# A change to a kernel

A Trainium2 kernel in Tile for eight cores. Each change is traced through the code before it is run; then its result is given, and at the end why.

## The inputs

From the reference program:

~~~python
D_MODEL = 1024
BATCH = 1
SEQ = 512
DEPTH = 2
GRID_W = 64
CTX_LEN = 256
N_MIXERS = 2
N_A_LAYERS = (DEPTH + 1) // 2
N_B_LAYERS = DEPTH // 2
CHUNK = 64
EPS = 1e-6
N_MOD = 6
A_HEADS = 8
A_DK = D_MODEL // 16
A_DV = D_MODEL // 8
A_PROJ = 2 * A_HEADS * A_DK + 2 * A_HEADS * A_DV + 4 * A_HEADS
CONV_W = 5
B_HEADS = 8
B_DK = D_MODEL // B_HEADS
B_DV = D_MODEL // B_HEADS
B_PROJ = 2 * B_HEADS * B_DK + 2 * B_HEADS * B_DV
ROPE_BASE = 10000.0
N_EXPERTS = 16
EXPERT_FF = D_MODEL
CAPACITY_FACTOR = 2
kernel_name = "hybrid_mlstm_retention_ec_moe_diffusion"
_drawn_inputs = setup_float32
def setup_float32(seed: int = 0) -> dict:
    key = jax.random.key(0)
    ks = jax.random.split(key, 24)
    f32 = jnp.float32
    D = D_MODEL
    nqk = 2 * A_HEADS * A_DK
    nrm = lambda k, shape, s: jax.random.normal(k, shape, f32) * s
    fbase = jnp.linspace(3.0, 6.0, A_HEADS, dtype=f32)
    dbase = jnp.log(2.0 ** (5.0 + jnp.arange(B_HEADS, dtype=f32)) - 1.0)
    return {
        "x": nrm(ks[0], (BATCH, SEQ, D), 1.0),
        "c": nrm(ks[1], (BATCH, D), 1.0),
        "ctx": nrm(ks[2], (BATCH, CTX_LEN, D), 1.0),
        "c_ctx": nrm(ks[3], (D,), 1.0),
        "ada_w": nrm(ks[4], (DEPTH, D, N_MOD * D), 0.5 * D ** -0.5),
        "ada_b": nrm(ks[5], (DEPTH, N_MOD * D), 0.02),
        "norm_mix_g": 1.0 + nrm(ks[6], (DEPTH, D), 0.02),
        "norm_ffn_g": 1.0 + nrm(ks[7], (DEPTH, D), 0.02),
        "final_norm_g": 1.0 + nrm(ks[8], (D,), 0.02),
        "mlstm_w_in": nrm(ks[9], (N_A_LAYERS, D, A_PROJ), D ** -0.5),
        "mlstm_conv_w": nrm(ks[10], (N_A_LAYERS, CONV_W, nqk), CONV_W ** -0.5),
        "mlstm_conv_b": nrm(ks[11], (N_A_LAYERS, nqk), 0.02),
        "mlstm_igate_b": nrm(ks[12], (N_A_LAYERS, 2, A_HEADS), 0.1),
        "mlstm_fgate_b": fbase + nrm(ks[13], (N_A_LAYERS, 2, A_HEADS), 0.1),
        "mlstm_head_norm_g": 1.0 + nrm(ks[14], (N_A_LAYERS, A_HEADS * A_DV), 0.02),
        "mlstm_w_out": nrm(ks[15], (N_A_LAYERS, A_HEADS * A_DV, D), (A_HEADS * A_DV) ** -0.5),
        "ret_w_in": nrm(ks[16], (N_B_LAYERS, D, B_PROJ), D ** -0.5),
        "ret_decay_logit": dbase + nrm(ks[17], (N_B_LAYERS, 2, B_HEADS), 0.1),
        "ret_group_norm_g": 1.0 + nrm(ks[18], (N_B_LAYERS, B_HEADS * B_DV), 0.02),
        "ret_w_out": nrm(ks[19], (N_B_LAYERS, B_HEADS * B_DV, D), (B_HEADS * B_DV) ** -0.5),
        "moe_router": nrm(ks[20], (DEPTH, D, N_EXPERTS), D ** -0.5),
        "moe_w_gate": nrm(ks[21], (DEPTH, N_EXPERTS, D, EXPERT_FF), D ** -0.5),
        "moe_w_up": nrm(ks[22], (DEPTH, N_EXPERTS, D, EXPERT_FF), D ** -0.5),
        "moe_w_down": nrm(ks[23], (DEPTH, N_EXPERTS, EXPERT_FF, D), EXPERT_FF ** -0.5),
    }
def setup_float32(seed=0):
    import zlib
    import numpy as np
    out = dict(_drawn_inputs(seed))
    spreads = {}
    factors = {'norm_mix_g': 5.897,
     'norm_ffn_g': 6.104,
     'final_norm_g': 2.999,
     'mlstm_conv_b': 8.0,
     'mlstm_igate_b': 8.0,
     'mlstm_head_norm_g': 8.0,
     'ret_group_norm_g': 8.0}
    for name, (base, spread) in spreads.items():
        noise = np.random.default_rng([zlib.crc32(name.encode()), seed]).standard_normal(out[name].shape)
        drawn = base * np.exp(spread * noise) if base else spread * noise
        out[name] = __import__('jax').numpy.asarray(drawn.astype(out[name].dtype))
    for name, factor in factors.items():
        out[name] = (out[name] * factor).astype(out[name].dtype)
    return out
def setup_inputs():
    return {k: jnp.asarray(v).astype(jnp.bfloat16) for k, v in setup_float32(0).items()}
~~~

## The kernel

This version passes the check below. Parts that the changes do not touch are left out, as marked.

~~~python
import numpy as np
import concourse.bass as bass
from concourse import mybir
F16 = mybir.dt.float16
F32 = mybir.dt.float32
BF = mybir.dt.bfloat16
ALU = mybir.AluOpType
ACT = mybir.ActivationFunctionType
AX = mybir.AxisListType
GROUPS = [list(range(8))]
EPS = 1e-6
D = 1024
ALL = ("core_a", "core_b", "hbm")
def input_shard_spec():
    return {
        "moe_w_gate": (None, ALL, None, None),
        "moe_w_up": (None, ALL, None, None),
        "moe_w_down": (None, ALL, None, None),
    }
def _tables():
    p = np.arange(128)
    ident = np.eye(128, dtype=np.float32)
    ustrict = (p[:, None] < p[None, :]).astype(np.float32)
    ones = np.ones((128, 128), np.float32)
    perm = np.zeros((128, 128), np.float32)
    for d in range(128):
        if d % 64 < 32:
            perm[d + 32, d] = -1.0
        else:
            perm[d - 32, d] = 1.0
    i64 = (p[:, None] % 64 == np.arange(64)[None, :]).astype(np.float32)
    summ = np.zeros((128, 6, 96), np.float32)
    for a in range(6):
        summ[p, a, a * 16 + p % 16] = 1.0
    iota = np.broadcast_to(np.arange(64, dtype=np.float32) - 1000.0, (128, 64))
    n = np.arange(512)
    inv = 10000.0 ** (-np.arange(32) / 32.0)
    cs = np.zeros((128, 2, 512), np.float32)
    for d in range(128):
        pos = n // 64 if d < 64 else n % 64
        ang = pos * inv[d % 32]
        cs[d, 0], cs[d, 1] = np.cos(ang), np.sin(ang)
    h16 = np.concatenate(
        [ident, ustrict, ones, perm, i64, summ.reshape(128, 576), iota, cs.reshape(128, 1024)], axis=1
    ).astype(np.float16)
    anti = ident[:, ::-1]
    lst = np.zeros((128, 12), np.float32)
    nmask = np.full((128, 12), -1e30, np.float32)
    for d in range(2):
        for a in range(6):
            lst[6 * d + a, 6 * d + a + 1:6 * d + 6] = 1.0
            nmask[6 * d + a, 6 * d:6 * d + a] = 0.0
    causal = np.stack([np.where(p[:, None] <= p[None, :], 0.0, 30000.0), np.where(p[:, None] >= p[None, :], 0.0, 30000.0)], axis=1)
    h16 = np.concatenate([h16, causal.reshape(128, 256).astype(np.float16)], axis=1)
    f32 = np.concatenate([ident, anti, lst, nmask, ones], axis=1)
    return h16, f32.astype(np.float32)
def kernel(tc, ins, outs):
    nc = tc.nc
    from contextlib import ExitStack
    with ExitStack() as es:
        pool = es.enter_context(tc.sbuf_pool(name="main", bufs=1))
        wpool = es.enter_context(tc.sbuf_pool(name="wexp", bufs=5))
        pp = es.enter_context(tc.psum_pool(name="ps", bufs=1))
        dp = es.enter_context(tc.tile_pool(name="dr", bufs=1, space=bass.MemoryType.DRAM))
        with tc.manual_schedule(engines={mybir.EngineType.SP, mybir.EngineType.PE, mybir.EngineType.DVE, mybir.EngineType.Activation}):
            _body(tc, nc, ins, outs, pool, wpool, pp, dp)
def _body(tc, nc, ins, outs, pool, wpool, pp, dp):
    PE, V, A, G, SY = nc.tensor, nc.vector, nc.scalar, nc.gpsimd, nc.sync
    pid = nc.partition_id()
    cnt = [0]
    def sb(shape, dt, name, tag=None):
        return pool.tile(shape, dt, name=name, tag=tag or name)
    def bank(i, shape, dt=F32):
        cnt[0] += 1
        return pp.tile(shape, dt, name=f"ps{i}_{cnt[0]}", tag=f"b{i}")
    def mm(out, lhsT, rhs, start=True, stop=True):
        return PE.matmul(out, lhsT, rhs, start=start, stop=stop)
    def exchange(pairs):
        outs_ = [o for o, _, _ in pairs]
        with tc.collective(replica_groups=GROUPS, shared_outs=outs_, sems=len(pairs)) as cc:
            incs = []
            for s, (o, i, kw) in zip(cc.sems, pairs):
                incs.append(cc.remote_dma_broadcast_einops(o, i, remote_sem=s, **kw))
            for s, inc, (o, i, kw) in zip(cc.sems, incs, pairs):
                cc.wait_inc(s, inc, acquire=[o])
    h16_np, f32_np = _tables()
    t16 = nc.inline_tensor(h16_np, name="tab16")
    t32 = nc.inline_tensor(f32_np, name="tab32")
    A.preload_act_table_set("silu_and_others")
# ... lines 90 to 92 left out
    aw = [wpool.tile([128, 8, 768], BF, name=f"aw{i}", tag="w") for i in range(2)]
    awv = [ins["ada_w"][i].rearrange("(k p) n -> p k n", p=128) for i in range(2)]
    SY.dma_start(out=aw[0][:, :, 0:256], in_=awv[0][:, :, bass.ds(pid * 256, 256)])
    c32 = sb([128, f32_np.shape[1]], F32, "c32")
    A.dma_start(out=c32[:], in_=t32[:, :])
    abr = [sb([1, 768], BF, f"abr{i}") for i in range(2)]
    A.dma_start(out=abr[0][:, 0:256], in_=ins["ada_b"][0:1, bass.ds(pid * 256, 256)])
    grow = sb([16, 128], BF, "grow")
    A.dma_start(out=grow[:], in_=ins["norm_mix_g"].rearrange("a (k p) -> (a k) p", p=128))
    xraw = sb([128, 6, 1024], BF, "xraw", tag="X1")
    SY.dma_start(out=xraw[:, 0:2, :], in_=ins["ctx"][0].rearrange("(t p) d -> p t d", p=128))
    SY.dma_start(out=xraw[:, 2:4, :], in_=ins["x"][0, 0:256].rearrange("(t p) d -> p t d", p=128))
# ... lines 105 to 108 left out
    gb = sb([128, 4], BF, "gb")
    G.dma_start(out=gb[:, 0:2], in_=ins["mlstm_igate_b"][0, :, bass.ds(pid, 1)].rearrange("a b -> (a b)").partition_broadcast(128))
    G.dma_start(out=gb[:, 2:4], in_=ins["mlstm_fgate_b"][0, :, bass.ds(pid, 1)].rearrange("a b -> (a b)").partition_broadcast(128))
    cwb = sb([128, 5], BF, "cwb")
    G.dma_start(out=cwb[0:64, :], in_=ins["mlstm_conv_w"][0, :, bass.ds(pid * 64, 64)].rearrange("j m -> m j"))
    G.dma_start(out=cwb[64:128, :], in_=ins["mlstm_conv_w"][0, :, bass.ds(pid * 64 + 512, 64)].rearrange("j m -> m j"))
    cbb = sb([128, 1], BF, "cbb")
    G.dma_start(out=cbb[0:64, :], in_=ins["mlstm_conv_b"][0, bass.ds(pid * 64, 64)].unsqueeze(1))
    G.dma_start(out=cbb[64:128, :], in_=ins["mlstm_conv_b"][0, bass.ds(pid * 64 + 512, 64)].unsqueeze(1))
    gnb = sb([128, 2], BF, "gnb")
    G.dma_start(out=gnb[:, 0:1], in_=ins["mlstm_head_norm_g"][0, bass.ds(pid * 128, 128)].unsqueeze(1))
    G.dma_start(out=gnb[:, 1:2], in_=ins["ret_group_norm_g"][0, bass.ds(pid * 128, 128)].unsqueeze(1))
    dlg = sb([128, 2], BF, "dlg")
    G.dma_start(out=dlg[:], in_=ins["ret_decay_logit"][0, :, bass.ds(pid, 1)].rearrange("a b -> (a b)").partition_broadcast(128))
    rw = [sb([128, 8, 16], BF, f"rw{i}") for i in range(2)]
    off = [0]
    def cut16(n):
        o = off[0]
        off[0] += n
        return c16[:, o:o + n]
    c16 = sb([128, h16_np.shape[1]], F16, "c16")
    I16t, U16, ONE16, PERM, I64, SUMM, IOTA, CS, CAUS = [cut16(n) for n in (128, 128, 128, 128, 64, 576, 64, 1024, 256)]
    CAUS = CAUS.rearrange("p (c n) -> p c n", c=2)
    SUMM = SUMM.rearrange("p (a m) -> p a m", a=6)
    CS = CS.rearrange("p (c n) -> p c n", c=2)
    I32 = c32[:, 0:128]
    J32 = c32[:, 128:256]
    LST = c32[0:12, 256:268]
    NMASK = c32[0:12, 268:280]
    ONE32 = c32[:, 280:408]
    def load_expert(layer, which, e, p=None, tag="w", w=None, parts=(0, 1, 2, 3)):
        w = w if w is not None else (p or wpool).tile([128, 8, 1024], BF, name=f"we{layer}{which}{e}", tag=tag)
        src = ins["moe_w_" + which][layer, e].rearrange("(k p) n -> p k n", p=128)
        for q in parts:
            SY.dma_start(out=w[:, 2 * q:2 * q + 2, :], in_=src[:, 2 * q:2 * q + 2, :])
        return w
# ... lines 145 to 161 left out
    def warm_up(n, b=7):
        pw = bank(b, [128, 512])
        for _ in range(n):
            mm(pw[:], warm[:, 0:128], warm[:])
# ... lines 166 to 180 left out
    def gemv_cols(b, i, now=True):
        o = bank(b, [128, 2, 4])
        for c in range(2):
            sl = slice(c * 128, (c + 1) * 128)
            for k in range(8):
                mm(o[:, c, :], aw[i][:, k, sl], sc[:, k, :], start=(k == 0), stop=False)
            mm(o[:, c, :], abr[i][:, sl], ones14[:], start=False, stop=True)
        s_ = sb([128, 2, 2], F32, f"scol{i}")
        def reduce():
            V.tensor_reduce(s_[:], o[:].rearrange("p c (h v) -> p c v h", h=2), AX.X, ALU.add)
            return s_
        return reduce() if now else reduce
# ... lines 193 to 196 left out
    S1 = [sb([128, 8, 4], F32, f"S1{i}") for i in range(2)]
    exchange([(S1[0][:], s1[:].rearrange("p c v -> p (c v)"), dict(repeat="R p f -> S p R f"))])
    win = sb([128, 8, 388], BF, "win", tag="win")
    gcol = sb([128, 16], F32, "gcol")
    V.tensor_copy(gcol[:], pg[:])
    def columns(i):
        t = S1[i][:].rearrange("p r (c v) -> p (r c) v", c=2)
        Ac = sb([128, 8, 2], F32, f"Ac{i}")
        V.scalar_tensor_tensor(Ac[:], t[:, 8:16, :], 1.0, gcol[:, 8 * i:8 * i + 8].unsqueeze(2).to_broadcast([128, 8, 2]), ALU.add, ALU.mult)
        return Ac, t[:, 0:8, :]
# ... lines 207 to 213 left out
    def square_a(t):
        A.activation(junk[:], xraw[:, t, :], ACT.Square, accum_out=ssq[:, t:t + 1])
    def square_v(t):
        V.scalar_tensor_tensor(junk2[:], xraw[:, t, :], 1.0, xraw[:, t, :], ALU.mult, ALU.mult, accum_out=ssq[:, t:t + 1])
    def rstd_a(g):
        sl = slice(2 * g, 2 * g + 2)
        A.activation(lnv[:, sl], ssq[:, sl], ACT.Ln, bias=epst[:], scale=1.0 / D)
        A.activation(rstd[:, sl], lnv[:, sl], ACT.Exp, scale=-0.5)
    def diag_v(g):
        for t in (2 * g, 2 * g + 1):
            V.tensor_scalar(dg[:, t, :], I16, rstd[:, t:t + 1], None, ALU.mult)
# ... lines 225 to 243 left out
    V.tensor_copy(win[0:1, 0, 0:1], rstd[0:1, 0:1])
    SY.dma_start(out=win[:, :, 0:64], in_=wv[:, :, bass.ds(pid * 64, 64)])
    SY.dma_start(out=win[:, :, 64:128], in_=wv[:, :, bass.ds(pid * 64 + 512, 64)])
    SY.dma_start(out=win[:, :, 128:256], in_=wv[:, :, bass.ds(pid * 128 + 1024, 128)])
    SY.dma_start(out=win[:, :, 260:388], in_=wv[:, :, bass.ds(pid * 128 + 2048, 128)])
    SY.dma_start(out=c16[:], in_=t16[:, :])
    SY.dma_start(out=aw[0][:, :, 256:768], in_=awv[0][:, :, bass.ds(pid * 512 + 2048, 512)])
    SY.dma_start(out=abr[0][:, 256:768], in_=ins["ada_b"][0:1, bass.ds(pid * 512 + 2048, 512)])
    SY.dma_start(out=aw[1][:, :, 0:256], in_=awv[1][:, :, bass.ds(pid * 256, 256)])
    SY.dma_start(out=aw[1][:, :, 256:768], in_=awv[1][:, :, bass.ds(pid * 512 + 2048, 512)])
    SY.dma_start(out=abr[1][:, 0:256], in_=ins["ada_b"][1:2, bass.ds(pid * 256, 256)])
    SY.dma_start(out=abr[1][:, 256:768], in_=ins["ada_b"][1:2, bass.ds(pid * 512 + 2048, 512)])
    for i in range(2):
        SY.dma_start(out=rw[i][:], in_=ins["moe_router"][i].rearrange("(k p) n -> p k n", p=128))
# ... lines 258 to 261 left out
    for which, e in (("gate", 0), ("up", 0)):
        exp_w[0, which, e] = load_expert(0, which, e)
    SY.dma_start(out=xown[0:64, :], in_=ins["x"][0, bass.ds(pid * 64, 64), :])
    SY.dma_start(out=xown[64:96, :], in_=ins["ctx"][0, bass.ds(pid * 32, 32), :])
    SY.dma_start(out=gf[0][:], in_=ins["norm_ffn_g"][0].partition_broadcast(96))
    wout = sb([128, 8, 1024], BF, "wout", tag="wout")
# ... lines 268 to 280 left out
    for v in range(4):
        V.tensor_copy(win[:, :, 256 + v:257 + v], wga[:, :, bass.ds(pid + 8 * v, 1)])
    gb32 = sb([128, 4], F32, "gb32")
    V.tensor_copy(gb32[:], gb[:])
# ... lines 285 to 306 left out
    def group_V(g):
        pv = pvs[g] = bank(5 + g, [128, 2, 132])
        for t in range(2):
            for k in range(8):
                mm(pv[:, t, :], hT[:, k, (2 * g + t) * 128:(2 * g + t + 1) * 128], win[:, k, 128:260], start=(k == 0), stop=(k == 7))
    def group_gates(g):
        gv = pvs[g][:, :, 128:132].rearrange("p t (a d) -> p d t a", d=2)
        bv = gb32[:].rearrange("p (a d) -> p d a", d=2)
        d0 = gsb[:, :, 0, 2 * g:2 * g + 2].rearrange("p a s -> p s a")
        V.tensor_tensor(d0, gv[:, 0], bv[:, 0].unsqueeze(1).to_broadcast([128, 2, 2]), ALU.add)
        for t in range(2):
            V.tensor_tensor(gsb[:, :, 1, 6 + bpos[2 * g + t]], gv[:, 1, t], bv[:, 1], ALU.add)
    def group_v(g):
        V.tensor_copy(vt[:, 2 * g:2 * g + 2, 0:128], pvs[g][:, :, 0:128])
    def group_QK(g):
        o = pqk[g][:]
        for k in range(8):
            mm(o, win[:, k, 0:128], hT[:, k, 256 * g:256 * g + 256], start=(k == 0), stop=(k == 7))
        A.copy(pq[:, 2:258] if g == 0 else pq[:, 262 + 256 * (g - 1):518 + 256 * (g - 1)], o)
# ... lines 326 to 338 left out
    D2 = [dp.tile([2, 8, 512], F16, name=f"D2{i}") for i in range(2)]
    s2 = [sb([2, 512], F16, f"s2{i}") for i in range(2)]
    def gemv_rows(i, b):
        o2 = bank(b, [2, 512])
        for k in range(8):
            mm(o2[:], sc[:, k, 0:2], aw[i][:, k, 256:768], start=(k == 0), stop=False)
        mm(o2[:], ones14[:, 0:2], abr[i][:, 256:768], start=False, stop=True)
        return o2
# ... lines 347 to 379 left out
    def conv_c():
        for j in range(5):
            mm(pcc[:], dgc[:, j, :], pq[:, j:256 + j], start=(j == 0), stop=(j == 4))
    def conv_l():
        for j in range(5):
            mm(pcv[:], dgc[:, j, :], pq[:, 260 + j:772 + j], start=(j == 0), stop=(j == 4))
        for (c, p_) in ((slice(0, 256), pcc), (slice(256, 768), pcv)):
            for w in (1, 0):
                A.activation(qkT[:, w, c], p_[64 * w:64 * w + 64, :], ACT.Silu, bias=cb32[64 * w:64 * w + 64, :])
# ... lines 389 to 396 left out
    def o_gate(p_, c0, c1, k0):
        for k in range(k0, k0 + 4):
            mm(p_[:], win[:, k, 260:388], hT[:, k, c0:c1], start=(k == 0), stop=(k == 7))
    def o_tanh(p_, c0, c1):
        A.activation(so[:, c0:c1], p_[:], ACT.Tanh, scale=0.5)
# ... lines 402 to 438 left out
    def sq(d, t):
        return t if d == 0 else bpos[t]
# ... lines 441 to 444 left out
    AA = [sb([128, 6, 768], F16, f"AA{d}", tag=f"X{d+1}") for d in range(2)]
# ... lines 446 to 452 left out
    def mrows(d, part=2):
        ML, MC, MD = pm[d]
# ... lines 455 to 467 left out
    def direction(d, order, fill):
        ML, MC, MD = pm[d]
        for x, t in enumerate(order):
# ... lines 471 to 478 left out
            E = epool[ns[0] % 3]
            ns[0] += 1
            bias = gbias[:, d, sq(d, t):sq(d, t) + 1]
            A.activation(E[:, t * 128:(t + 1) * 128], own, ACT.Exp, bias=bias, scale=-1.0)
            if cr and cr[1] > cr[0]:
                A.activation(E[:, cr[0]:cr[1]], MC[:, cr[0]:cr[1]], ACT.Exp, bias=bias, scale=-1.0)
            if r[1] > r[0]:
# ... lines 486 to 499 left out
    def value(d, tiles):
        for i in tiles:
            if d == 0:
                js = list(range(0, i + 1))
            else:
                js = list(range(i, 2)) if i < 2 else [0, 1] + list(range(i, 6))
            for x, j in enumerate(js):
                mm(pav[d][i // 3][:, i % 3, 0:129], AA[d][:, j, i * 128:(i + 1) * 128], vt[:, j, 0:129], start=(x == 0), stop=(x == len(js) - 1))
    def denominators(d, h):
        sl = slice(3 * h, 3 * h + 3)
        V.tensor_tensor(rden[:, d, sl], pav[d][h][:, :, 128], flt[:, d, sl], ALU.max)
        V.scalar_tensor_tensor(rden[:, d, sl], pav[d][h][:, :, 128], -1.0, rden[:, d, sl], ALU.mult, ALU.max)
        V.reciprocal(rden[:, d, sl], rden[:, d, sl])
# ... lines 513 to 519 left out
    def other_rows(part):
        if part == 0:
            pm[1] = [bank(b, [128, 512]) for b in mb[1][0:2]] + [None]
        else:
            pm[1][2] = bank(mb[1][2], [128, 512])
        mrows(1, part)
    def gemv_part(i, o2, k0):
        for k in range(k0, k0 + 4):
            mm(o2[:], sc[:, k, 0:2], aw[i][:, k, 256:768], start=(k == 0), stop=False)
        if k0 == 4:
            mm(o2[:], ones14[:, 0:2], abr[i][:, 256:768], start=False, stop=True)
    L = lambda f, *a: (lambda: f(*a))
# ... lines 532 to 534 left out
    def yv0():
        for i in range(6):
            A.activation(yv[:, i, :], pav[0][i // 3][:, i % 3, 0:128], ACT.Copy, scale=rden[:, 0, i:i + 1])
    def late():
        pav[1][1] = bank(6, [128, 3, 130])
        value(1, (5,))
# ... lines 541 to 548 left out
    for h in (1, 0):
# ... lines 550 to 557 left out
        G.tensor_tensor(yr[:, sl], yss[:, sl], mhalf[:, sl], ALU.pow)
    exchange([(D2[0][:], s2[0][:], dict(repeat="R p f -> S p R f"))])
    for i in (3, 4, 5, 0, 1, 2):
        V.tensor_scalar(yb[:, i, :], yv[:, i, :], yr[:, i:i + 1], None, ALU.mult)
# ... lines 562 to 566 left out
    yrcv = sb([128, 8, 96], F16, "yrcv")
    exchange([(yrcv[:], ysnd[:], dict(rearrange="R p S f -> S p R f"))])
    TL = sb([128, 896], F16, "TL")
    A.activation(TL[:], tl[:], ACT.Exp)
    TC = sb([128, 640], F16, "TC")
    TC2 = sb([128, 640], F16, "TC2", tag="vt")
    A.activation(TC[:], iot2[:], ACT.Exp, scale=lg[:, 0:1])
    A.activation(TC2[:], iot2[:], ACT.Exp, scale=lg2[:, 1:2], bias=lb768[:])
    D2f = [d[:].rearrange("p r f -> p (r f)") for d in D2]
    mods = [dict(), dict()]
    def bcast(layer, m, nm, scale_g=None):
        o = sb([96, 1024], F16, f"bc{layer}{m}", tag=f"bc{m}")
        sl = slice((m - 2) * 1024, (m - 1) * 1024)
        SY.dma_start(out=o[0:64, :], in_=D2f[layer][0, sl].partition_broadcast(64))
        n = 64
        if layer == 0:
            n = 96
            SY.dma_start(out=o[64:96, :], in_=D2f[layer][1, sl].partition_broadcast(32))
        if scale_g is not None:
            V.scalar_tensor_tensor(o[0:n, :], o[0:n, :], 1.0, scale_g[0:n, :], ALU.add, ALU.mult)
        mods[layer][nm] = o
    def bcast_out(layer):
        o = sb([128, 1024], F16, f"bc{layer}5", tag="bc5")
        SY.dma_start(out=o[:], in_=D2f[layer][0, 3072:4096].partition_broadcast(128))
        oc = None
        if layer == 0:
            oc = sb([128, 512], F16, "bc5c", tag="dg")
            for hf in range(2):
                SY.dma_start(out=oc[64 * hf:64 * hf + 64, :], in_=D2f[layer][1, 3072 + 512 * hf:3584 + 512 * hf].partition_broadcast(64))
        mods[layer]["g5"] = (o, oc)
    bcast(0, 2, "g2")
    bcast(0, 4, "a4", gf[0])
    bcast(0, 3, "b3")
    bcast_out(0)
    wg1 = wpool.tile([128, 8, 1024], BF, name="we0gate1", tag="w")
    V.tensor_copy(wg1[0:1, 0, 0:1], ysnd[0:1, 0, 0:1])
    exp_w[0, "gate", 1] = load_expert(0, "gate", 1, w=wg1)
    wu1_0 = wpool.tile([128, 8, 1024], BF, name="we0up1", tag="w")
    wd0_ = wpool.tile([128, 8, 1024], BF, name="we0down0", tag="w")
    gf[1] = sb([96, 1024], BF, "gf1", tag="gf")
    def residual_and_norm(xin, po, gate, n, nm, a4=None, layer=0):
        xo = sb([96, 1024], F32, "xo" + nm, tag="xo" + nm[-1])
        s2_ = sb([96, 2], F32, "sq" + nm)
        jp = bank(2, [96, 512])
        xa = sb([96, 1024], F16, "xa" + nm, tag="hrow") if a4 is not None else None
        hTo = sb([128, 8, 96], F16, "hTo" + nm, tag="ysnd")
        for h in range(2):
            sl = slice(h * 512, (h + 1) * 512)
            V.tensor_tensor(xo[0:n, sl], po[h][0:n, :], gate[0:n, sl], ALU.mult)
            V.tensor_tensor(xo[0:n, sl], xo[0:n, sl], xin[0:n, sl], ALU.add)
            A.activation(jp[0:n, :], xo[0:n, sl], ACT.Square, scale=1.0 / 32, accum_out=s2_[0:n, h:h + 1])
            if layer == 0 and h == 0:
                logit_bias(0, 96, 7)
            if layer == 0 and h == 1:
                lb_copy()
            if xa is not None:
                V.tensor_tensor(xa[0:n, sl], xo[0:n, sl], a4[0:n, sl], ALU.mult)
                pt = bank((6, 3)[h], [128, 4, 96], F16)
                for k in range(4):
                    PE.transpose(pt[:, k, 0:n], xa[0:n, (4 * h + k) * 128:(4 * h + k + 1) * 128], I16[0:n, 0:n])
                (A.copy if h == 0 else V.tensor_copy)(hTo[:, 4 * h:4 * h + 4, 0:n], pt[:, :, 0:n])
                if layer == 0 and h == 0:
                    lb_copy = logit_bias2(0, 96)
        s = sb([96, 1], F32, "s" + nm)
        G.tensor_scalar(s[0:n, :], s2_[0:n, 0:1], s2_[0:n, 1:2], EPS, ALU.add, ALU.add)
        r = sb([96, 1], F32, "rs" + nm)
        G.tensor_tensor(r[0:n, :], s[0:n, :], mhalf[0:n, 0:1], ALU.pow)
        return xo, (r, xa, hTo)
    def norm_of(po, n, nm):
        xo = sb([96, 1024], F32, "xo" + nm, tag="xo" + nm[-1])
        s2_ = sb([96, 2], F32, "sq" + nm)
        jp = bank(2, [96, 512])
        for h in range(2):
            A.activation(jp[0:n, :], po[h][0:n, :], ACT.Square, scale=1.0 / 32, accum_out=s2_[0:n, h:h + 1])
            V.tensor_copy(xo[0:n, h * 512:(h + 1) * 512], po[h][0:n, :])
        s = sb([96, 1], F32, "s" + nm)
        G.tensor_scalar(s[0:n, :], s2_[0:n, 0:1], s2_[0:n, 1:2], EPS, ALU.add, ALU.add)
        r = sb([96, 1], F32, "rs" + nm)
        G.tensor_tensor(r[0:n, :], s[0:n, :], mhalf[0:n, 0:1], ALU.pow)
        return xo, (r, None)
    def wout_proj(w, y, n):
        po = [bank(4, [96, 512]), bank(5, [96, 512])]
        for h in range(2):
            for k in range(8):
                mm(po[h][0:n, :], y[:, k, 0:n], w[:, k, h * 512:(h + 1) * 512], start=(k == 0), stop=(k == 7))
        return po
    LB = [None, None]
    RW = [None] * 4
    AB1 = [None]
    rov = ins["ret_w_out"][0].rearrange("(k p) n -> p k n", p=128)
    def logit_bias(layer, n, b=6):
        b3 = mods[layer]["b3"]
        pt = bank(b, [128, 8, 96], F16)
        for k in range(8):
            PE.transpose(pt[:, k, 0:n], b3[0:n, k * 128:(k + 1) * 128], I16[0:n, 0:n])
        bT = sb([128, 8, 96], F16, f"bT{layer}", tag="yb")
        A.copy(bT[:, :, 0:n], pt[:, :, 0:n])
        LB[layer] = bT
    def logit_bias2(layer, n, b=7):
        bT = LB[layer]
        pl = bank(b, [96, 16])
        for k in range(8):
            mm(pl[0:n, :], bT[:, k, 0:n], rw[layer][:, k, :], start=(k == 0), stop=(k == 7))
        LB[layer] = sb([96, 16], F32, f"LB{layer}", tag="LB")
        return lambda: A.copy(LB[layer][0:n, :], pl[0:n, :])
    def moe(layer, xin, rs, n):
        nm = str(layer)
        nt = 6 if n == 96 else 4
        wc = n
        m = mods[layer]
        r, xa, hTo = rs
        plg = bank(7, [96, 16])
        for k in range(8):
            mm(plg[0:n, :], hTo[:, k, 0:n], rw[layer][:, k, :], start=(k == 0), stop=(k == 7))
        if layer == 0:
            o21 = gemv_rows(1, 4)
            s1b = gemv_cols(5, 1, False)
        else:
            warm_up(6, 4)
        lo_ = sb([96, 16], F32, "lo" + nm, tag="lo")
        V.scalar_tensor_tensor(lo_[0:n, :], plg[0:n, :], r[0:n, :], LB[layer][0:n, :], ALU.mult, ALU.add)
        nmx = sb([96, 1], F32, "nmx" + nm, tag="nmx")
        V.tensor_reduce(nmx[0:n, :], lo_[0:n, :], AX.X, ALU.max)
        V.tensor_scalar(nmx[0:n, :], nmx[0:n, :], -1.0, None, ALU.mult)
        ee = sb([96, 16], F32, "ee" + nm, tag="ee")
        es_ = sb([96, 1], F32, "es" + nm, tag="es")
        A.activation(ee[0:n, :], lo_[0:n, :], ACT.Exp, bias=nmx[0:n, :], accum_out=es_[0:n, :])
        V.reciprocal(es_[0:n, :], es_[0:n, :])
        V.tensor_scalar(ee[0:n, :], ee[0:n, :], es_[0:n, :], None, ALU.mult)
        ag = sb([128, nt, 16], F32, "ag" + nm, tag="ag")
        exchange([(ag[:], ee[0:n, :], dict(repeat="R (a t) e -> S (R t) a e", sizes=dict(a=nt)))])
        h = sb([96, 1024], F16, "h" + nm, tag="junk")
        for hf in range(2):
            sl = slice(hf * 512, (hf + 1) * 512)
            V.scalar_tensor_tensor(h[0:n, sl], xa[0:n, sl], r[0:n, :], m["b3"][0:n, sl], ALU.mult, ALU.add)
        H = sb([128, 6, 1024], F16, "H" + nm, tag=("X1", "X2")[layer])
        prs = [(H[:, 0:4, :], h[0:64, :], dict(repeat="R (a t) d -> S (R t) a d", sizes=dict(a=4)))]
        if nt == 6:
            prs.append((H[:, 4:6, :], h[64:96, :], dict(repeat="R (a t) d -> S (R t) a d", sizes=dict(a=2))))
        exchange(prs)
        if layer == 0:
            A.copy(s2[1][:], o21[:])
        col = sb([128, 6, 2], F32, "col" + nm, tag="col")
        V.tensor_copy(col[:, 0:nt, :], ag[:, :, bass.ds(pid * 2, 2)])
        cb = sb([128, 3, 6, 2], BF, "cb" + nm, tag="cb")
        cr_ = sb([128, 6, 2], F32, "cr" + nm, tag="cr")
        V.tensor_copy(cb[:, 0, 0:nt, :], col[:, 0:nt, :])
        V.tensor_tensor(cr_[:, 0:nt, :], col[:, 0:nt, :], cb[:, 0, 0:nt, :], ALU.subtract)
        V.tensor_copy(cb[:, 1, 0:nt, :], cr_[:, 0:nt, :])
        V.tensor_tensor(cb[:, 2, 0:nt, :], cr_[:, 0:nt, :], cb[:, 1, 0:nt, :], ALU.subtract)
        pb = [bank(0, [128, 512]), bank(1, [128, 512])]
        pbc = [bank(2, [128, 256]), bank(3, [128, 256])] if nt == 6 else None
        for (a0, a1) in ((0, 4), (4, nt)):
            for e in range(2):
                for a in range(a0, a1):
                    o = pb[e][:, a * 128:(a + 1) * 128] if a < 4 else pbc[e][:, (a - 4) * 128:(a - 3) * 128]
                    for q in range(3):
                        mm(o, cb[:, q, a, e:e + 1].to_broadcast([128, 128]), I16, start=(q == 0), stop=(q == 2))
        warm_up(6, 6)
        if layer == 0:
            s1b = s1b()
            exchange([(D2[1][:], s2[1][:], dict(repeat="R p f -> S p R f")),
                      (S1[1][:], s1b[:].rearrange("p c v -> p (c v)"), dict(repeat="R p f -> S p R f"))])
        if layer == 0:
            V.tensor_copy(wu1_0[0:1, 0, 0:1], ag[0:1, 0, 0:1])
            exp_w[0, "up", 1] = load_expert(0, "up", 1, w=wu1_0)
            V.tensor_copy(wd0_[0:1, 0, 0:1], ag[0:1, 0, 0:1])
            exp_w[0, "down", 0] = load_expert(0, "down", 0, w=wd0_)
            wd1 = pool.tile([128, 8, 1024], BF, name="we0down1", tag="wout")
            V.tensor_copy(wd1[0:1, 0, 0:1], ag[0:1, 0, 0:1])
            exp_w[0, "down", 1] = load_expert(0, "down", 1, w=wd1)
            rwin = RW[0] = sb([128, 8, 512], BF, "rwin", tag="win")
            V.tensor_copy(rwin[0:1, 0, 0:1], ag[0:1, 0, 0:1])
            rv = ins["ret_w_in"][0].rearrange("(k p) n -> p k n", p=128)
            for q in range(4):
                SY.dma_start(out=rwin[:, :, 128 * q:128 * q + 128], in_=rv[:, :, bass.ds(pid * 128 + 1024 * q, 128)])
            RW[2] = wpool.tile([128, 8, 1024], BF, name="rwout", tag="w")
            RW[1] = exp_w[1, "gate", 0] = load_expert(1, "gate", 0, parts=(0, 1))
        if layer == 1:
            wd0 = pool.tile([128, 8, 1024], BF, name="we1down0", tag="wout")
# ... lines 747 to 755 left out
        if layer == 0:
            G.tensor_tensor(TL[:, 384:512], TL[:, 384:512], I16, ALU.add)
            G.tensor_tensor(TC[:], TC[:], TC2[:], ALU.add)
        for a in range(nt):
            w = 512 if a < 4 else 256
            src = [pb[e][:] if a < 4 else pbc[e][:] for e in range(2)]
            V.tensor_scalar(jk[:, 0:w], src[0], col[:, a, 0:1], 0.0, ALU.is_gt, ALU.add, accum_out=rv_[:, a:a + 1])
            A.activation(jk2[:, 0:w], src[1], ACT.Sign, bias=ncol[:, a:a + 1], accum_out=ra_[:, a:a + 1])
        msk = sb([128, 6, 2], F16, "msk" + nm, tag="msk")
        for (e, r_) in ((0, rv_), (1, ra_)):
            for (lo, hi, cap, w) in ((0, 4, 64.0, 512), (4, 6, 32.0, 256)):
                if lo < nt:
                    V.tensor_scalar(msk[:, lo:hi, e], r_[:, lo:hi], cap if e == 0 else 2.0 * cap - (w - 1), None, ALU.is_lt)
        pps = bank(7, [128, 6, 2])
        for a in range(nt):
            prev = list(range(0, a)) if a < 4 else list(range(4, a))
            mm(pps[:, a, :], U16, msk[:, a, :], start=True, stop=not prev)
            for b in prev:
                mm(pps[:, a, :], ONE16, msk[:, b, :], start=False, stop=(b == prev[-1]))
        slot = sb([128, 6, 2], F32, "slot" + nm, tag="slot")
        V.scalar_tensor_tensor(slot[:, 0:nt, :], msk[:, 0:nt, :], -1000.0, pps[:, 0:nt, :], ALU.mult, ALU.add)
        S = sb([128, 4, 2, 64], F16, "S" + nm, tag="ex")
        Sg = sb([128, 4, 2, 64], F16, "Sg" + nm, tag="lf")
        Sc = sb([128, 2, 2, 32], F16, "Sc" + nm, tag="Sc")
        Sgc = sb([128, 2, 2, 2, 32], F16, "Sgc" + nm, tag="wga")
        def one_hot(o, a0, a1, w):
            n_ = a1 - a0
            V.tensor_tensor(o[:], IOTA[:, 0:w].unsqueeze(1).unsqueeze(1).to_broadcast([128, n_, 2, w]),
                            slot[:, a0:a1, :].unsqueeze(3).to_broadcast([128, n_, 2, w]), ALU.is_equal)
        def gated(og, o, a0, a1, w):
            G.tensor_tensor(og, o[:], col[:, a0:a1, :].unsqueeze(3).to_broadcast([128, a1 - a0, 2, w]), ALU.mult)
        one_hot(S, 0, 4, 64)
        if nt == 6:
            one_hot(Sc, 4, 6, 32)
        gated(Sg[:], S, 0, 4, 64)
        if nt == 6:
            for c in range(2):
                gated(Sgc[:, :, c], Sc, 4, 6, 32)
        xhl = [sb([96, 1024], F16, f"xhl{nm}{q}", tag=("xown", "bc2")[q]) for q in range(2)]
        G.tensor_copy(xhl[0][0:n, :], xin[0:n, :])
        G.tensor_tensor(xhl[1][0:n, :], xin[0:n, :], xhl[0][0:n, :], ALU.subtract)
        xsT = sb([128, 8, 2, wc], F16, "xsT" + nm, tag="qkT")
        for k2 in range(4):
            pd = bank((4, 5, 6, 3)[k2], [128, 2, 192])
            for kk in range(2):
                k = 2 * k2 + kk
                for a in range(4):
                    mm(pd[:, kk, 0:128], H[:, a, k * 128:(k + 1) * 128], S[:, a, :, :], start=(a == 0), stop=(a == 3))
                if nt == 6:
                    for a in range(2):
                        mm(pd[:, kk, 128:192], H[:, 4 + a, k * 128:(k + 1) * 128], Sc[:, a, :, :], start=(a == 0), stop=(a == 1))
            cp = V.tensor_copy if k2 % 2 == 0 else A.copy
            cp(xsT[:, 2 * k2:2 * k2 + 2, :, 0:64], pd[:, :, 0:128].rearrange("p k (e s) -> p k e s", e=2))
            if nt == 6:
                cp(xsT[:, 2 * k2:2 * k2 + 2, :, 64:96], pd[:, :, 128:192].rearrange("p k (e s) -> p k e s", e=2))
        def scatter_matrices():
            pst = bank(0, [128, 6, 128], F16)
            for a in range(4):
                PE.transpose(pst[:, a, :], Sg[:, a, :, :].rearrange("p e s -> p (e s)"), I16)
            if nt == 6:
                for a in range(2):
                    PE.transpose(pst[:, 4 + a, :], Sgc[:, a, :, :, :].rearrange("p h e s -> p (h e s)"), I16)
            ST = sb([128, 6, 128], F16, "ST" + nm, tag="pq")
            V.tensor_copy(ST[:, 0:4, :], pst[:, 0:4, :])
            if nt == 6:
                V.tensor_copy(ST[:, 4:6, :], pst[:, 4:6, :])
            return ST
        hid = [None, None]
        for e in range(2):
            wg, wu = exp_w[layer, "gate", e], exp_w[layer, "up", e]
            bg = ((0, 1), (4, 5))[e]
            bu = ((2, 7), (6, 3))[e]
            hid[e] = sb([128, 8, wc], F16, f"hid{nm}{e}", tag=f"E{1+e}")
            pgs = [bank(bg[q], [128, 4, 96]) for q in range(2)]
            pus = [bank(bu[q], [128, 4, 96]) for q in range(2)]
            for (w, pss) in ((wg, pgs), (wu, pus)):
                for f in range(8):
                    for k in range(8):
                        mm(pss[f // 4][:, f % 4, 0:wc], w[:, k, f * 128:(f + 1) * 128], xsT[:, k, e, :], start=(k == 0), stop=(k == 7))
                if e == 1 and w is wg:
                    ST = scatter_matrices()
            for q in range(2):
                sg = sb([128, 4, wc], F32, f"sg{nm}{e}{q}", tag=("sg0", "yb")[q])
                A.activation(sg[:], pgs[q][:, :, 0:wc], ACT.Silu)
                V.tensor_tensor(hid[e][:, 4 * q:4 * q + 4, :], sg[:], pus[q][:, :, 0:wc], ALU.mult)
        yl = sb([128, 1024], F16, "yl" + nm, tag="so")
        yc = sb([128, 512], F16, "yc" + nm, tag="yv")
        wd = [exp_w[layer, "down", e] for e in range(2)]
        part = sb([128, 6, 1024], F16, "part" + nm, tag=("X2", "X1")[layer])
        recv = sb([128, 6, 1024], F16, "recv" + nm, tag=("X1", "X2")[layer])
        po = [bank(0, [96, 512]), bank(1, [96, 512])]
        def residual(hf):
            for q in range(2):
                mm(po[hf][0:n, :], I16[0:n, 0:n], xhl[q][0:n, hf * 512:(hf + 1) * 512], start=(q == 0), stop=False)
        py = [bank(2, [128, 512]), bank(4, [128, 512])]
        pyc = bank(7, [128, 512]) if nt == 6 else None
        gl_, gc_ = m["g5"]
        turn = [0]
        def down(hf, f0, f1):
            for f in range(f0, f1):
                for e in range(2):
                    mm(py[hf][64 * e:64 * e + 64, :], hid[e][:, f, 0:64], wd[e][:, f, hf * 512:(hf + 1) * 512], start=(f == 0), stop=(f == 7))
            if f1 == 8:
                V.tensor_tensor(yl[:, hf * 512:(hf + 1) * 512], py[hf][:], gl_[:, hf * 512:(hf + 1) * 512], ALU.mult)
        def down_ctx(f0, f1):
            for f in range(f0, f1):
                for q in range(4):
                    hf, e = q // 2, q % 2
                    mm(pyc[32 * q:32 * q + 32, :], hid[e][:, f, 64:96], wd[e][:, f, hf * 512:(hf + 1) * 512], start=(f == 0), stop=(f == 7))
            if f1 == 8:
                V.tensor_tensor(yc[:], pyc[:], gc_[:], ALU.mult)
        def scatter(hf, tiles, cp):
            sl = slice(hf * 512, (hf + 1) * 512)
            for a, c in zip(tiles, cp):
                psc = bank((5, 6, 3, 2)[turn[0] % 4], [128, 512])
                turn[0] += 1
                if a < 4:
                    mm(psc[:], ST[:, a, :], yl[:, sl])
                else:
                    mm(psc[:], ST[64 * hf:64 * hf + 64, a, :], yc[64 * hf:64 * hf + 64, :])
                (A.copy if c == "a" else V.tensor_copy)(part[:, a, sl], psc[:])
        down(0, 0, 8)
        if nt == 6:
            down_ctx(0, 4)
            scatter(0, (0, 1), "av")
            down_ctx(4, 6)
            scatter(0, (2, 3), "av")
            down_ctx(6, 8)
            down(1, 0, 4)
            for a in (4, 5):
                scatter(0, (a,), "a")
                scatter(1, (a,), "v")
            down(1, 4, 8)
            scatter(1, (0, 1, 2, 3), "avav")
        else:
            down(1, 0, 4)
            scatter(0, (0, 1), "av")
            down(1, 4, 6)
            scatter(0, (2, 3), "av")
            down(1, 6, 8)
            scatter(1, (0, 1, 2, 3), "avav")
        residual(0)
        warm_up(4)
        exchange([(recv[:, 0:nt, q * 512:(q + 1) * 512], part[:, 0:nt, q * 512:(q + 1) * 512],
                   dict(rearrange="R (S t) a d -> S (R t) a d")) for q in range(2)])
        if layer == 0:
            AB1[0] = columns(1)
            V.tensor_copy(RW[1][0:1, 4, 0:1], part[0:1, 3, 1023:1024])
            load_expert(1, "gate", 0, w=RW[1], parts=(2, 3))
            RW[3] = exp_w[1, "up", 0] = load_expert(1, "up", 0, parts=(0, 1))
        for hf in range(2):
            sl = slice(hf * 512, (hf + 1) * 512)
            if hf == 1:
                residual(1)
            for a in range(nt):
                mm(po[hf][0:n, :], SUMM[:, a, 0:n], recv[:, a, sl], start=False, stop=(a == nt - 1))
        return po
    warm_up(8)
    po = wout_proj(wout, yrcv, 96)
    x1, r1 = residual_and_norm(xown, po, mods[0]["g2"], 96, "a0", mods[0]["a4"])
    po = moe(0, x1, r1, 96)
    x2, r2 = norm_of(po, 96, "b1")
    Ac1, Bc1 = AB1[0]
    xn1 = sb([96, 1024], F16, "xn1", tag="hrow")
    hs = sb([128, 8, 96], F16, "hs", tag="ysnd")
    Hg = sb([128, 8, 8, 96], F16, "Hg", tag="X2")
    warm_up(8)
    V.tensor_scalar(xn1[:, 0:512], x2[:, 0:512], r2[0][:], None, ALU.mult)
    A.activation(xn1[:, 512:1024], x2[:, 512:1024], ACT.Copy, scale=r2[0][:])
    for h in range(2):
        for k2 in range(2):
# ... lines 927 to 932 left out
            for kk in range(2):
# ... lines 934 to 940 left out
                else:
                    A.activation(hs[:, k, 64:96], pt[:, kk, 64:96], ACT.Identity, bias=Bc1[:, k, 1:2], scale=Ac1[:, k, 1:2])
    exchange([(Hg[:, :, 4 * h:4 * h + 4, :], hs[:, 4 * h:4 * h + 4, :], dict(repeat="R p k t -> S p R k t")) for h in range(2)])
    warm_up(9, 6)
    SY.dma_start(out=gf[1][:], in_=ins["norm_ffn_g"][1].partition_broadcast(96))
# ... lines 946 to 958 left out
    def project(h, which):
        for (o, c0, lat) in which:
            for k in range(4 * h, 4 * h + 4):
                mm(o[:], rwin[:, k, c0:c0 + 128], Hg[:, :, k, 0:64] if lat else Hg[:, :, k, 64:96], start=(k == 0), stop=(k == 7))
# ... lines 963 to 969 left out
    A.activation(ks[:, 256:768], pk_[:], ACT.Copy, scale=kscale)
    tr_ = sb([128, 512], F32, "tr_", tag="yv")
    tr2 = sb([128, 512], F32, "tr2", tag="rows")
    tk_ = sb([128, 512], F32, "tk_", tag="qkT")
    tk2 = sb([128, 512], F32, "tk2", tag="xown")
    qr = sb([128, 512], F16, "qr", tag="gl")
    prq, prk = bank(6, [128, 512]), bank(4, [128, 512])
    mm(prq[:], PERM, qs[:])
    project(1, pa[2:])
    A.activation(ks[:, 0:256], pkc[:], ACT.Copy, scale=kscale)
    mm(prk[:], PERM, ks[:, 256:768])
    G.tensor_tensor(tr_[:], qs[:], CS[:, 0, :], ALU.mult)
    G.tensor_tensor(tk_[:], ks[:, 256:768], CS[:, 0, :], ALU.mult)
    project(0, pb_[0:2])
    project(1, pb_[0:2])
    vTs = sb([128, 768], F16, "vTs", tag="vt")
    V.tensor_tensor(tr2[:], prq[:], CS[:, 1, :], ALU.mult)
    V.tensor_tensor(tk2[:], prk[:], CS[:, 1, :], ALU.mult)
    V.tensor_tensor(qr[:], tr_[:], tr2[:], ALU.add)
    V.tensor_tensor(ks[:, 256:768], tk_[:], tk2[:], ALU.add)
    pls = [bank((0, 1, 2, 6, 4)[t], [128, 512]) for t in range(5)]
    def logits(t):
        mm(pls[t][:], ks[:, t * 128:(t + 1) * 128], qr[:])
    vr = sb([128, 6, 128], F16, "vr", tag="E0")
    AR = sb([128, 6, 512], F16, "AR", tag="X1")
    lc = [sb([128, 512], F16, f"lc{t}", tag=f"E{1+t}") for t in range(2)]
    A.copy(vTs[:, 0:256], pvc[:])
    A.copy(vTs[:, 256:768], pvl[:])
    for t in range(5):
        logits(t)
    for t in range(2):
        A.copy(lc[t][:], pls[t][:])
        G.tensor_tensor(AR[:, t, :], lc[t][:], TC[:, 128 - 128 * t:640 - 128 * t], ALU.mult)
    pls.append(bank(0, [128, 512]))
    logits(5)
    pvt = bank(3, [128, 6, 128], F16)
    for u in range(6):
        PE.transpose(pvt[:, u, :], vTs[:, u * 128:(u + 1) * 128], I16)
    A.copy(vr[:, 0:3, :], pvt[:, 0:3, :])
    A.copy(vr[:, 3:6, :], pvt[:, 3:6, :])
    for a in range(4):
        V.tensor_tensor(AR[:, 2 + a, :], pls[2 + a][:], TL[:, 384 - 128 * a:896 - 128 * a], ALU.mult)
    project(0, pb_[2:])
    st6 = sb([128, 4, 6], F32, "st6")
    mv = sb([128, 4, 2], F32, "mv")
    rv4 = sb([128, 4], F32, "rv4")
    yb1 = sb([128, 4, 128], F16, "yb1", tag="ml")
    pyt = bank(6, [128, 512], F16)
    povs = [bank((1, 2, 4, 0)[i], [128, 128]) for i in range(4)]
    for i in range(4):
        for x, j in enumerate((2, 3, 4, 5, 0, 1)):
            mm(povs[i][:], AR[:, j, i * 128:(i + 1) * 128], vr[:, j, :], start=(x == 0), stop=(x == 5))
    project(1, pb_[2:])
    gs = sb([128, 512], F32, "gs", tag="so")
    A.activation(gs[:], pgl[:], ACT.Silu)
    A.activation(gs[:], gs[:], ACT.Copy, scale=gnc[:, 1:2])
    logit_bias(1, 64, 3)
    warm_up(2, 7)
    for i in range(4):
        V.bn_stats(st6[:, i, :], povs[i][:])
        V.bn_aggr(mv[:, i, :], st6[:, i, :])
        if i % 2:
            sl = slice(i - 1, i + 1)
            G.tensor_scalar(rv4[:, sl], mv[:, sl, 1], EPS, None, ALU.add)
            G.tensor_tensor(rv4[:, sl], rv4[:, sl], mhalf[:, 0:2], ALU.pow)
    for i in range(4):
        V.tensor_scalar(yb1[:, i, :], povs[i][:], mv[:, i, 0:1], rv4[:, i:i + 1], ALU.subtract, ALU.mult)
        PE.transpose(pyt[:, i * 128:(i + 1) * 128], yb1[:, i, :], I16)
    ys1 = sb([128, 8, 64], F16, "ys1", tag="ysnd")
    V.tensor_tensor(ys1[:].rearrange("p r t -> p (r t)"), pyt[:], gs[:], ALU.mult)
    V.tensor_copy(wg1_[0:1, 6, 0:1], ys1[0:1, 0, 0:1])
    load_expert(1, "gate", 1, w=wg1_, parts=(3,))
    exp_w[1, "up", 1] = load_expert(1, "up", 1)
    V.scalar_tensor_tensor(mods[1]["a4"][0:64, :], mods[1]["a4"][0:64, :], 1.0, gf[1][0:64, :], ALU.add, ALU.mult)
    yc1 = sb([128, 8, 64], F16, "yc1", tag="yrcv")
    logit_bias2(1, 64)()
    warm_up(4)
    exchange([(yc1[:], ys1[:], dict(rearrange="R p S f -> S p R f"))])
    po = wout_proj(rwout, yc1, 64)
    fng = sb([64, 1024], BF, "fng", tag="gf")
    SY.dma_start(out=fng[:], in_=ins["final_norm_g"][:].partition_broadcast(64))
    x3, r3 = residual_and_norm(x2, po, mods[1]["g2"], 64, "c0", mods[1]["a4"], 1)
    po = moe(1, x3, r3, 64)
    x4, r4 = norm_of(po, 64, "d1")
    fo = sb([64, 1024], BF, "fo", tag="hrow")
    FO = sb([128, 2, 4, 512], BF, "FO", tag="X1")
    ov = outs[0][0].rearrange("(p a) d -> p a d", a=4)
    for h in range(2):
        sl = slice(h * 512, (h + 1) * 512)
        V.scalar_tensor_tensor(fo[:, sl], x4[0:64, sl], r4[0][0:64, :], fng[:, sl], ALU.mult, ALU.mult)
    exchange([(FO[:, h, :, :], fo[:, h * 512:(h + 1) * 512], dict(repeat="R (t a) d -> S (R t) a d", sizes=dict(a=4))) for h in range(2)])
    for h in range(2):
        SY.dma_start(out=ov[:, :, h * 512:(h + 1) * 512], in_=FO[:, h, :, :])
~~~

## The check

Each version is built for the chip and then run in the instruction-level simulator with its race detector on. The run must end, and the outputs must be finite and agree with the reference within bounds. A version can fail by a data race, a semaphore race, a deadlock, NaN or inf, wrong values, a read of memory that it has not written, or a refusal by the build. The simulator fills memory that was never written with NaN and refuses most reads of bytes that still belong to an earlier tile. Tile gives a tile its slot at its first write; tiles of one tag take their slots in the order in which the code first writes them, while other ready work may be reordered; a deadlock over slots is found when the kernel is built.

## Change 1, to the kernel above

~~~diff
--- before.py
+++ after.py
@@ -1,6 +1,8 @@
 import numpy as np
 import concourse.bass as bass
 from concourse import mybir
+from concourse.libnrt import PhysicalAddress
+from concourse.replica_groups import get_dma_mask_from_physical, logical_to_physical_core_id
 F16 = mybir.dt.float16
 F32 = mybir.dt.float32
 BF = mybir.dt.bfloat16
@@ -653,6 +655,7 @@
     LB = [None, None]
     RW = [None] * 4
     AB1 = [None]
+    FOT = [None]
     rov = ins["ret_w_out"][0].rearrange("(k p) n -> p k n", p=128)
     def logit_bias(layer, n, b=6):
         b3 = mods[layer]["b3"]
@@ -838,6 +841,9 @@
                 sg = sb([128, 4, wc], F32, f"sg{nm}{e}{q}", tag=("sg0", "yb")[q])
                 A.activation(sg[:], pgs[q][:, :, 0:wc], ACT.Silu)
                 V.tensor_tensor(hid[e][:, 4 * q:4 * q + 4, :], sg[:], pus[q][:, :, 0:wc], ALU.mult)
+            if layer == 1 and e == 0:
+                FOT[0] = wpool.tile([128, 2, 4, 512], BF, name="FO", tag="w")
+                V.memset(FOT[0][:], 0.0)
         yl = sb([128, 1024], F16, "yl" + nm, tag="so")
         yc = sb([128, 512], F16, "yc" + nm, tag="yv")
         wd = [exp_w[layer, "down", e] for e in range(2)]
@@ -1052,11 +1058,22 @@
     po = moe(1, x3, r3, 64)
     x4, r4 = norm_of(po, 64, "d1")
     fo = sb([64, 1024], BF, "fo", tag="hrow")
-    FO = sb([128, 2, 4, 512], BF, "FO", tag="X1")
-    ov = outs[0][0].rearrange("(p a) d -> p a d", a=4)
+    FO = FOT[0]
+    ov = outs[0][0].rearrange("(a p) d -> p a d", p=128)
     for h in range(2):
         sl = slice(h * 512, (h + 1) * 512)
         V.scalar_tensor_tensor(fo[:, sl], x4[0:64, sl], r4[0][0:64, :], fng[:, sl], ALU.mult, ALU.mult)
-    exchange([(FO[:, h, :, :], fo[:, h * 512:(h + 1) * 512], dict(repeat="R (t a) d -> S (R t) a d", sizes=dict(a=4))) for h in range(2)])
+    with tc.collective(replica_groups=GROUPS, shared_outs=[FO[:, 0, :, :], FO[:, 1, :, :]], sems=2) as cc:
+        for arm in tc.SwitchCoreId([mybir.EngineType.Pool]):
+            me = arm.logical % 8
+            phys = [logical_to_physical_core_id(arm.logical - me + r, arm.node_id_4) for r in range(8)]
+            to = PhysicalAddress.from_phys(phys[0])
+            for h in range(2):
+                cc.remote_dma(FO[64 * (me % 2):64 * (me % 2) + 64, h, me // 2, :], fo[:, h * 512:(h + 1) * 512], remote_sem=cc.sems[h],
+                              pid=to.pnc, routing_id=to.rid, dma_engine_mask=get_dma_mask_from_physical(phys[me], phys[0]))
+            if me == 0:
+                inc = sum(get_dma_mask_from_physical(p, phys[0]).bit_count() for p in phys)
+                for h in range(2):
+                    cc.wait_inc(cc.sems[h], inc, acquire=[FO[:, h, :, :]])
     for h in range(2):
         SY.dma_start(out=ov[:, :, h * 512:(h + 1) * 512], in_=FO[:, h, :, :])
~~~

### Trace

1. Hunks in order.
- Imports: `PhysicalAddress`, `get_dma_mask_from_physical` and `logical_to_physical_core_id`. No memory is touched.
- `FOT = [None]`, a Python holder placed before `moe` is called.
- In `moe`, after the `q` loop of each `e`, with `layer == 1 and e == 0`: a tile "FO" [128, 2, 4, 512] BF from `wpool`, tag "w", and `V.memset(FOT[0][:], 0.0)`.
- At the end: FO leaves tag "X1". `ov` becomes `(a p) d -> p a d`. The final broadcast becomes a hand-written collective with two semaphores, in which every core sends only to `phys[0]` and only `me == 0` waits.

2. Names. `FOT` is bound before either call of `moe`, and the closure reads it when called. `moe(0, ...)` skips the branch, and `moe(1, ...)` fills it once, at e = 0. `FO = FOT[0]` follows `moe(1, ...)`, so it is not None.

3. Space. FO takes 2·4·512·2 = 8192 bytes per partition. A "w" slot is sized by [128, 8, 1024] BF, which is 16384 bytes. FO fits an existing slot, so the tag does not grow. Tag "X1" keeps its size because `xraw`, H and `recv` (6·1024·2 = 12288 bytes) are larger than FO.

4. Slots of "w", five of them. Can FO's first write wait for something behind it? The order of the `tile` calls is aw0, aw1, we0gate0, we0up0, we0gate1, we0up1, we0down0, rwout, we1gate0, we1up0, then gate1 and up1 of layer 1. Lines 747 to 755 are partly unseen and may hold down1 of layer 1, in this or another tag.

At FO's memset, `wout_proj(rwout, yc1, 64)` is past. The gate0 and up0 matmuls of layer 1 are also traced before it: `for (w, pss) in ((wg, pgs), (wu, pus))` at e = 0 reads them for the last time. The tiles still needed are gate1, up1 and at most down1, which is three of five.

If FO takes the slot of gate0 or up0, the memset on V waits for PE's e = 0 matmuls. V's preceding instruction, `V.tensor_tensor(hid[e]..., sg[:], pus[q]..., ALU.mult)`, already needs those results. None of those matmuls waits on the memset. No "w" tile is first written after FO in the printed lines, so nothing queues behind its long life. No cycle appears.

5. The memset operand. VectorE writes SBUF bf16, 4096 contiguous elements, in at most three free dimensions, with no PSUM and no second input. It is legal. Its V neighbours are the `hid` multiply before it and e = 1's work after it, and neither shares bytes with FO. The SBUF skill page does not restrict a memset of this form.

6. Output indices. Core `me` owns rows `pid * 64` to `pid * 64 + 63`, from the load of `xown[0:64, :]`. It writes partitions 64·(me%2) to +63 at a = me//2.
- me = 0: partitions 0..63, a = 0, so rows 0..63.
- me = 3: partitions 64..127, a = 1, so rows 128+64 = 192..255, equal to 3·64.
- me = 7: partitions 64..127, a = 3, so rows 384+64 = 448..511.

The new view gives row a·128 + p, which agrees. The old view p·4 + a belonged to the removed `(t a)` split, and both sides changed together. Column half h is kept by `FO[:, h, me // 2, :]`, the source `fo[:, h*512:(h+1)*512]` and the final `ov[:, :, h*512:(h+1)*512]`. Source and destination are both [64, 512] BF.

7. Coverage on core 0. Eight senders times two halves give disjoint regions that fill [128, 2, 4, 512]. Two remote writes do not overlap.

8. Could a remote write reach core 0 before its memset? The memset is in `moe(1)`, and the sends follow `norm_of`. `shared_outs=[FO[:, 0, :, :], FO[:, 1, :, :]]` names both halves, and a collective's ready signals are what its peers wait for, so core 0's readiness covers its earlier accesses of FO, memset included. Independently, core 0's memset precedes its e = 1 work and its layer-1 `part` exchange, whose waits need data from every core. A peer cannot reach the final sends until core 0 has sent its `part`, and core 0's `part` is computed from `hid[1]`, written by V behind the memset in a strict FIFO queue. The order closes by data as well.

9. Who writes `fo` before it is sent? Both V instructions of `for h in range(2)` stand before the collective. The sends read `fo`, and the dependency from DVE to Pool is tracked.

10. Semaphore values. Each sender adds, per half, what its engine mask carries, with `remote_sem=cc.sems[h]`. The wait is `inc = sum(get_dma_mask_from_physical(p, phys[0]).bit_count() for p in phys)`. The loop over `phys` includes core 0's own send, and core 0 does issue one, since the send precedes `if me == 0`. The source/destination pair in the mask call, `phys[me], phys[0]`, is the one summed. Each side has 64 partitions, and by the Trainium skill's DMA page the largest k ≤ 16 dividing 64 is 16, so no mask of 1, 2, 4, 8 or 16 engines is left with an idle member.

Can the wait pass early? It requires the total of all eight senders, so a partial sum cannot meet it. The two halves use separate semaphores, and no later collective reuses them in the printed code. The DMA page's warning about two in-flight DMAs on one semaphore concerns a wait for a partial count, and this wait is for the whole.

11. Cores 1 to 7 have no `wait_inc`, and receive no increment on their own semaphores either, as `to` is always `phys[0]`. Nothing there can hang. Their closing `SY.dma_start(out=ov..., in_=FO[:, h, :, :])` reads FO's memset bytes: written, finite, this tile's own. Without the memset this would be a read of unwritten memory; line `V.memset(FOT[0][:], 0.0)` closes it.

12. On core 0, the closing DMA reads FO after `cc.wait_inc(cc.sems[h], inc, acquire=[FO[:, h, :, :]])`. That is the only reader, and it is ordered behind the acquire.

13. What do the outputs of cores 1 to 7 hold? Zeros in all 512 rows, where the old version held the full result. Every core of the old version wrote all of `outs[0]`, so either each core has its own output or the writes all met in one place. The outputs are likely per core. Whether the comparison reads core 0 only or every core is not stated. The code's shape, an explicit gather to logical core 0 and a filler on the others, fits a result taken from core 0. If every core is compared, the zeros are wrong values.

14. Weighing. Slots, indices, increments, readiness and acquires all close. The riskiest new access is the remote write into core 0's FO after the memset, closed by `shared_outs` and by the layer-1 `part` exchange behind V's memset. The remaining doubt is step 13: zeros on seven cores would be F if every copy were compared. The forecast is a pass.

Verdict before the run: it passes the check (chance of passing: 66 in 100).

### Result

The version passed the check.

## Why change 1 passed

A near version read memory that it had not written, or went out of bounds:

~~~text
concourse.bass_interp.WorkerFailure: Worker process crashed during simulation: 2 (exit code 1), 3 (exit code 1), 4 (exit code 1), 5 (exit code 1), 6 (exit code 1), 7 (exit code 1), 8 (exit code 1)
Worker 2 raised RuntimeError: Attempt to read data for sbuf tensor FO_2593 (id: 241) accessed memory that's potentially conflicting with
- part1_2494 (line 74, id: 234)
(The other workers' errors are in this exception's `raised`, and on stderr.)
~~~

From that version to this one:

~~~diff
--- before.py
+++ after.py
@@ -656,4 +656,5 @@
     RW = [None] * 4
     AB1 = [None]
+    FOT = [None]
     rov = ins["ret_w_out"][0].rearrange("(k p) n -> p k n", p=128)
     def logit_bias(layer, n, b=6):
@@ -841,4 +842,7 @@
                 A.activation(sg[:], pgs[q][:, :, 0:wc], ACT.Silu)
                 V.tensor_tensor(hid[e][:, 4 * q:4 * q + 4, :], sg[:], pus[q][:, :, 0:wc], ALU.mult)
+            if layer == 1 and e == 0:
+                FOT[0] = wpool.tile([128, 2, 4, 512], BF, name="FO", tag="w")
+                V.memset(FOT[0][:], 0.0)
         yl = sb([128, 1024], F16, "yl" + nm, tag="so")
         yc = sb([128, 512], F16, "yc" + nm, tag="yv")
@@ -1055,5 +1059,5 @@
     x4, r4 = norm_of(po, 64, "d1")
     fo = sb([64, 1024], BF, "fo", tag="hrow")
-    FO = sb([128, 2, 4, 512], BF, "FO", tag="X1")
+    FO = FOT[0]
     ov = outs[0][0].rearrange("(a p) d -> p a d", p=128)
     for h in range(2):
~~~

The risk lies on the seven cores to which nothing is sent. Every `cc.remote_dma` goes to `phys[0]`, yet every core runs `SY.dma_start(out=ov..., in_=FO[:, h, :, :])`. `V.memset(FOT[0][:], 0.0)` keeps that read right: it gives FO its slot in "w" and fills all of FO.

The near version has `FO = sb([128, 2, 4, 512], BF, "FO", tag="X1")` and no memset. In layer 1 `part` has tag `("X2","X1")[layer]`, that is "X1". The message names the pair: a read of FO against `part1_2494`. It lists workers 2 to 8, seven of eight; the missing one is likely the receiver, whose FO the eight senders fill.

The deciding rule is the check's: most reads of bytes that still belong to an earlier tile are refused, here the closing DMA's read of FO.

On core 0 the memset must precede the peers' writes. V issues it before the `hid[1]` products, from which core 0's `part` comes, and no peer reaches its last send without that `part`. The one `wait_inc` line, run once per half, holds no engine. Each store after the join waits, on every core, for the largest total over the arms, to which the join pads arms without a wait.

On a chip the near version would likely store stale bytes on seven cores; not run.

The trace in hindsight. Step 11 decided it: the seven idle cores read FO, and the memset closes that read, as the near version's message confirms. Step 8 rightly orders the memset before the peers' writes.

False in step 11: cores 1 to 7 "receive no increment on their own semaphores". They get no remote one, but the join pads their arms to core 0's total, and the closing stores wait for it; its finding that nothing hangs stands.

Step 10 leans on a guess, applying the DMA page's k rule to remote sends with an explicit mask. Step 4 touched left-out lines for down1 of layer 1. The pass shows that no count fell short and no slot deadlocked, though not that the k rule is the reason. It also settles step 13's doubt: zeros in 512 rows on seven cores do not fail the check.

To carry over. When a broadcast becomes a gather to one core but every core still reads the destination tile, check that each non-receiving core writes the whole tile first, and that this write on the receiver is ordered before the peers' sends.
